# A change to a kernel

A Trainium2 kernel in Tile. Each change is traced through the code before it is run; then its result is given, and at the end why.

## The inputs

From the reference program:

~~~python
D_MODEL = 2048
BATCH = 1
SEQ = 512
DEPTH = 1
N_MIXERS = 4
PLE_DIM = 256
EPS = 1e-6
BLOCK = 128
SWA_HEADS = 32
SWA_KV_HEADS = 4
SWA_HEAD_DIM = 64
SWA_GROUP = SWA_HEADS // SWA_KV_HEADS
SWA_WIDTH = SWA_HEADS * SWA_HEAD_DIM
SWA_KV_WIDTH = SWA_KV_HEADS * SWA_HEAD_DIM
WINDOW = 128
REL_BUCKETS = 32
REL_MAX_DIST = 128
CONV_WIDTH = D_MODEL
CONV_TAPS = 3
SSM_WIDTH = D_MODEL
SSM_GROUP = 16
SSM_STATE = 64
SSM_GROUPS = SSM_WIDTH // SSM_GROUP
DT_MIN = 1e-3
DT_MAX = 1e-1
FOX_HEADS = 32
FOX_HEAD_DIM = 64
FOX_WIDTH = FOX_HEADS * FOX_HEAD_DIM
kernel_name = 'hybrid_swa_conv_s5_fox_trunk'
~~~

The reference program's inputs, by name, type and shape:

~~~text
x: float32 [1, 512, 2048]
p: float32 [1, 1, 512, 256]
norm_g: float32 [1, 2048]
final_g: float32 [2048]
rel_bias: float32 [32, 32]
swa_w_in: float32 [1, 2048, 4608]
swa_w_out: float32 [1, 2048, 2048]
swa_sinks: float32 [1, 32]
conv_w_in: float32 [0, 2048, 8192]
conv_kernel: float32 [0, 3, 2048]
conv_w_out: float32 [0, 2048, 2048]
ssm_w_in: float32 [0, 2048, 4096]
ssm_lam_re: float32 [0, 128, 64]
ssm_lam_im: float32 [0, 128, 64]
ssm_log_dt: float32 [0, 128]
ssm_b_re: float32 [0, 128, 64, 16]
ssm_b_im: float32 [0, 128, 64, 16]
ssm_c_re: float32 [0, 128, 16, 64]
ssm_c_im: float32 [0, 128, 16, 64]
ssm_d: float32 [0, 2048]
ssm_w_glu: float32 [0, 2048, 4096]
ssm_b_glu: float32 [0, 4096]
ssm_w_out: float32 [0, 2048, 2048]
fox_w_in: float32 [0, 2048, 8192]
fox_w_fg: float32 [0, 2048, 32]
fox_b_fg: float32 [0, 32]
fox_w_out: float32 [0, 2048, 2048]
ple_proj: float32 [1, 256, 2048]
ple_norm: float32 [1, 2048]
ple_gate: float32 [1, 2048, 2048]
~~~

## The kernel

This version passes the check below. Parts that the changes do not touch are left out, as marked.

~~~python
from contextlib import ExitStack
from functools import partial as partial_of
import numpy as np
import concourse.bass as bass
import concourse.tile as tile
from concourse import mybir
from concourse._compat import with_exitstack
F32 = mybir.dt.float32
F32R = mybir.dt.float32r
AF = mybir.ActivationFunctionType
ALU = mybir.AluOpType
AX = mybir.AxisListType
PSUM = bass.MemoryType.PSUM
D = 2048
S = 512
P = 128
KC = D // P
NB = S // P
HEADS = 32
KVH = 4
HD = 64
PAIRS = HEADS // 2
TWOS = PAIRS // 2
HB = P // 2
UNITS = S // HB
QB = P // 4
KEYS = P + QB
BUCKETS = 32
MAX_DIST = 128
WINDOW = 128
PLE = 256
EPS = 1e-6
MASKED = -3.0e38
TOEP = 384
WARM = 24
XW = S + 1 + 768
def bucket_of(dist):
    exact = BUCKETS // 2
    d = np.maximum(dist, 1).astype(np.float32)
    large = exact + (
        np.log(d / exact) / np.log(MAX_DIST / exact) * (BUCKETS - exact)
    ).astype(np.int32)
    large = np.minimum(large, BUCKETS - 1)
    return np.where(dist < exact, dist, large).astype(np.int32)
@with_exitstack
def trunk_kernel(ctx: ExitStack, tc: tile.TileContext, a: dict):
    nc = tc.nc
    def pool(name, bufs=1, **kw):
        return ctx.enter_context(tc.tile_pool(name=name, bufs=bufs, **kw))
    ctx.enter_context(tc.manual_schedule(engines={mybir.EngineType.PE, mybir.EngineType.SP}))
    const = pool("const")
    psum = pool("psum", bufs=2, space=PSUM)
    banks_s = ExitStack()
    others = {"s": banks_s.enter_context(tc.tile_pool(name="psum_s", bufs=2, space=PSUM))}
    pn = const.tile([P, KC], F32, name="pn")
    whole = pool("whole", bufs=4)
    wpool = pool("wpool", bufs=3)
    acts = pool("acts", bufs=KC // 2)
    mid = ExitStack()
    more = mid.enter_context(tc.tile_pool(name="more", bufs=KC // 2))
    def quarter(name):
        return whole.tile([P, 4, S], F32, tag="quarter", name=name)
    def bank(name, tag):
        return others.get(tag, psum).tile([P, 512], F32, tag=tag, name=name)
    WE = 1024
    class Weights:
        def __init__(self, ahead):
            self.srcs, self.ahead, self.raw, self.made = [], ahead, [], []
            self.todo, self.asked, self.apart = [], 0, False
        def add(self, src):
            self.srcs.append(src)
        def load(self, upto):
            for i in range(len(self.raw), upto):
                self.raw.append(wpool.tile([P, WE], F32, tag="wraw", name=f"wraw{i}"))
                nc.sync.dma_start(self.raw[i], self.srcs[i])
        def _make(self, i):
            self.load(min(i + 2, len(self.srcs)))
            raw = self.raw[i]
            hi = wpool.tile([P, WE], F32R, tag="whi", name=f"whi{i}")
            lo = wpool.tile([P, WE], F32R, tag="wlo", name=f"wlo{i}")
            nc.scalar.copy(hi, raw)
            nc.vector.tensor_sub(lo, raw, hi.bitcast(F32))
            self.made.append(tuple(t.rearrange("p (k c) -> p k c", k=8) for t in (hi, lo)))
        def get(self, i):
            while self.asked <= min(i + self.ahead, len(self.srcs) - 1):
                self.todo.append(partial_of(self._make, self.asked))
                self.asked += 1
            while self.todo and not (self.apart and i < len(self.made)):
                self.todo.pop(0)()
            return self.made[i]
    W = Weights(ahead=2)
    def mm3(ps, sh, sl, mh, ml, first, last, more=False):
        nc.tensor.matmul(ps, sh, mh, start=first, stop=False, skip_group_check=more)
        nc.tensor.matmul(ps, sh, ml, start=False, stop=False, skip_group_check=more)
        nc.tensor.matmul(ps, sl, mh, start=False, stop=last, skip_group_check=more)
    sinkb = const.tile([P, TWOS], F32, name="sinkb")
    warm = const.tile([P, 1], F32, tag="one", name="warm")
    nc.vector.memset(warm, 1.0)
    nc.scalar.activation(warm, warm, AF.Sqrt)
    ones = nc.const_aps.tensor(1.0, [P, P], mybir.dt.bfloat16)
    warm_ps = bank("warm_ps", "o")
    for _ in range(WARM):
        nc.tensor.matmul(warm_ps[:, :P], ones, ones, start=True, stop=True)
    xh, xl = [], []
    q_ps = {t: bank(f"qps{t}", "p") for t in range(2)}
    blank = quarter("blank")[:, 0, : P // 2]
    nc.vector.memset(blank, 0.0)
    zeros = blank.bitcast(mybir.dt.bfloat16)
    row_of_ones = nc.const_aps.tensor(1.0, [P, S], mybir.dt.bfloat16)
    for t in range(2):
        nc.tensor.matmul(q_ps[t], zeros, row_of_ones, start=True, stop=False, skip_group_check=True)
    kt_ps = [bank(f"ktps{t}", "s") for t in range(2)]
    v_ps = [bank(f"vps{t}", "ttoo"[t]) for t in range(NB)]
    rstd1 = const.tile([P, NB], F32, name="rstd1")
    ssq1 = const.tile([P, NB], F32, tag="sums", name="ssq1")
    def run(gen):
        for _ in gen:
            pass
    def rsqrt_mean(out, ssq, n, nm):
        w = out.shape[-1]
        of = nm if w == 1 else "r"
        ms, rt, y, t = (
            const.tile([P, 1 if w == 1 else NB], F32, tag=f"{v}_{of}", name=f"{v}_{nm}")[:, :w]
# ... lines 124 to 141 left out
    for kind, c in kinds:
        for n in range(2):
            W.add(a["w_gate_in" if kind == "g" else "w_q"][c][:, n * WE : (n + 1) * WE])
    kvq = mid.enter_context(tc.tile_pool(name="kvq", bufs=1))
    rb = kvq.tile([P, S], F32, name="rb")
    pre = ExitStack()
    start_pool = pre.enter_context(tc.tile_pool(name="start", bufs=3))
    front = ExitStack()
    for k in range(KC):
# ... lines 151 to 156 left out
        both = start_pool.tile([P, 2 * 768], F32R, tag="w0s", name=f"w0s{k}")
        high_at, low_at = {512: 0, 0: 256, 256: 512}, {256: 768, 0: 1024, 512: 1280}
        def part_of(at, c, n=256):
            return both[:, at[c] : at[c] + n]
        def two_of(at):
            return both[:, min(at[0], at[256]) : max(at[0], at[256]) + 256].rearrange("p (n c) -> p n c", n=2)
        half = S // 2
        xw = start_pool.tile([P, XW], F32, tag="xw", name=f"xw{k}")
        parts = {0: (0, 2 * half + 1, XW), 1: (0, 3 * half + 1, XW)}.get(k, (0, XW))
        for c0, c1 in zip(parts, parts[1:]):
            nc.sync.dma_start(xw[:, c0:c1], a["first"][k][:, c0:c1])
        xr = xw[:, : 2 * (2 * half + 1)].rearrange("p (n c) -> p n c", n=2)[:, :, :half]
        g1 = xw[:, half : half + 1]
        w_at = {512: half + 1, 0: 3 * half + 1, 256: 4 * half + 1}
        room = acts if k < KC // 2 else more
        h = room.tile([P, S], F32R, tag="ah", name=f"xh{k}")
        l = room.tile([P, S], F32R, tag="al", name=f"xl{k}")
        h2, l2 = (v.rearrange("p (n c) -> p n c", n=2) for v in (h, l))
        def high(n=slice(0, 2)):
            nc.scalar.mul(h2[:, n], xr[:, n], g1)
        def low(n=slice(0, 2)):
            nc.vector.scalar_tensor_tensor(
                out=l2[:, n], in0=xr[:, n], scalar=g1, in1=h2[:, n].bitcast(F32), op0=ALU.mult, op1=ALU.subtract
            )
        def weights(c, n, cast):
            src = xw[:, w_at[c] : w_at[c] + n]
            to, rest = part_of(high_at, c, n), part_of(low_at, c) if n == 256 else two_of(low_at)[:, ::-1]
            cast(to, src)
            if n > 256:
                src, to = src.rearrange("p (n c) -> p n c", n=2), two_of(high_at)
            nc.vector.tensor_sub(rest, src, to.bitcast(F32))
        if k == 0:
            first, second = slice(0, 1), slice(1, 2)
# ... lines 190 to 224 left out
        for t in range(2):
            mm3(kt_ps[t], kh[t], kl[t], h, l, f, e)
        for part in "hl" if f else "lh":
            for t in range(NB):
                c = slice(t * P, (t + 1) * P)
                if part == "h":
                    nc.tensor.matmul(v_ps[t], h[:, c], part_of(high_at, 256, 512), start=f, stop=e, skip_group_check=True)
                else:
# ... lines 233 to 235 left out
        if 3 <= k < 3 + NB:
            t = k - 3
            xn = quarter(f"xn{t}").rearrange("p k t -> p (k t)")
            nc.sync.dma_start(xn, a["x"][t * P : (t + 1) * P, :])
            nc.scalar.activation(xn, xn, AF.Square, accum_out=ssq1[:, t : t + 1])
        if k == 9:
            run(rsqrt_mean(rstd1, ssq1, D, "r1"))
            rdram = tc.dram_tile([NB, P], F32, name="rdram")
            nc.gpsimd.dma_start(rdram.rearrange("t p -> p t"), rstd1)
            nc.gpsimd.dma_start(rb, rdram.rearrange("t p -> (t p)").partition_broadcast(P))
        if k == 10:
            for h in range(4):
                nc.sync.dma_start(sinkb[QB * h : QB * h + QB], a["sinks"][h].partition_broadcast(QB))
            nc.sync.dma_start(pn, a["ple_norm"])
    W.load(3)
    W.get(0)
    Q = {}
    def evac_q(c, ps, to=None):
        to = ps if to is None else to
        d, u = divmod(c, 2)
        if u == 0:
            Q[d] = kvq.tile([P, S // QB, 4, QB], F32R, tag="q", name=f"q{d}", bufs=2)
        halves = slice(0, 64), slice(64, 128)
        def scaled():
            nc.vector.scalar_tensor_tensor(out=to, in0=ps, scalar=HD ** -0.5, in1=rb, op0=ALU.mult, op1=ALU.mult)
        def split(low):
            for e in range(2):
                src = to[halves[e]].rearrange("p (s q) -> p s q", q=QB)
                hi, lo = Q[d][halves[e], :, 2 * u + e], Q[d][halves[1 - e], :, 2 * u + e]
                if low:
                    nc.vector.tensor_sub(lo, src, hi.bitcast(F32))
                else:
                    nc.scalar.copy(hi, src)
        return scaled, partial_of(split, False), partial_of(split, True)
    during = ExitStack()
# ... lines 271 to 276 left out
    first_q = [evac_q(c, q_ps[c], misc[:, 3 * c]) for c in range(2)]
    for part in (first_q[0][0], first_q[1][0], *first_q[0][1:], *first_q[1][1:]):
        part()
    both_kt = kvq.tile([P, 2, S], F32, name="kt")
    kt = [both_kt[:, t] for t in range(2)]
    K = {}
    def make_key(h):
        t, e = divmod(h, 2)
        k = K[h] = kvq.tile([P, S // QB, 2, QB], F32R, tag="k", name=f"k{h}", bufs=2)
        same = slice(64 * e, 64 * e + 64)
        def part(low):
            src = kt[t][same].rearrange("p (j k) -> p j k", k=QB)
            for o in (slice(0, 64), slice(64, 128)):
                if low:
                    nc.vector.tensor_sub(k[o, :, 1], src, k[same, :, 0].bitcast(F32))
                else:
                    nc.scalar.copy(k[o, :, 0], src)
        return partial_of(part, False), partial_of(part, True)
    heads = lambda v: v.rearrange("p (h d) -> p h d", h=KVH)
    V = [kvq.tile([P, KVH, 2, HD], F32R, name=f"V{t}") for t in range(NB)]
    def split(dst, v):
        return (
            lambda: nc.scalar.copy(dst[:, :, 0, :], heads(v)),
            lambda: nc.vector.tensor_sub(dst[:, :, 1, :], heads(v), dst[:, :, 0, :].bitcast(F32)),
        )
    nc.vector.tensor_mul(kt[0], kt_ps[0], rb)
    for part in make_key(0):
        part()
    nc.vector.tensor_mul(kt[1], kt_ps[1], rb)
    full = quarter("values").rearrange("p k (t c) -> p (k t) c", t=2)
    values = [full[:, t] for t in range(NB)]
    for t in range(NB):
# ... lines 309 to 311 left out
        )
    for part in split(V[0], values[0]):
        part()
    relb, tvec = misc[:HEADS, 1, :BUCKETS], misc[:HEADS, 2, :TOEP]
    nc.gpsimd.dma_start(relb, a["rel"])
    nc.gpsimd.memset(tvec, MASKED)
    exact = BUCKETS // 2
    bk = bucket_of(np.arange(WINDOW))
    nc.gpsimd.tensor_copy(tvec[:, P - 1 : P - 1 + exact], relb[:, :exact])
    for b in range(exact, BUCKETS):
        d = np.nonzero(bk == b)[0]
        if len(d):
            lo, n = P - 1 + int(d.min()), len(d)
            nc.gpsimd.tensor_copy(tvec[:, lo : lo + n], relb[:, b : b + 1].to_broadcast([HEADS, n]))
    tdram = tc.dram_tile([HEADS, TOEP], F32, name="tdram")
    nc.gpsimd.dma_start(tdram, tvec)
    pre.close()
    banks_s.close()
    spsum = mid.enter_context(tc.tile_pool(name="psum_w", bufs=1, space=PSUM))
    operands = mid.enter_context(tc.tile_pool(name="operands", bufs=1, reuse_waits="tile"))
    apool = mid.enter_context(tc.tile_pool(name="attn", bufs=1, reuse_waits="tile"))
    U, T, PT, O, gates, biases = {}, {}, {}, {}, {}, {}
    DV = operands.tile([P, NB - 1, 2, KVH * 2 * HD], F32R, name="DV")
    twice = operands.tile([P, KVH * 2 * HD], F32R, name="twice")
    def spread_first():
        src = V[0][:HB].rearrange("p h l d -> p (h l d)").bitcast(F32)
        for o in range(2):
            nc.sync.dma_start(twice[HB * o : HB * o + HB].bitcast(F32), src)
    diffs = {}
    def make_diff(n):
        if n == 1:
            diffs["all"] = quarter("diffs").rearrange("p k t -> p (k t)")
        w = KVH * HD
        v = values[0] if n == 3 else diffs["all"][:, 3 * S + (n - 1) * w : 3 * S + n * w]
        lower, upper = slice(0, HB), slice(HB, P)
        nc.gpsimd.tensor_sub(v[lower], values[n][lower], values[n - 1][lower])
        nc.gpsimd.tensor_sub(v[upper], values[n - 1][upper], values[n][upper])
        dst = diffs["all"][:, (n - 1) * S : n * S].bitcast(F32R)
        diffs[n] = split(dst.rearrange("p (h l d) -> p h l d", h=KVH, l=2), v)
    def spread_diff(n):
        src = diffs["all"][:, (n - 1) * S : n * S]
        for b in range(2):
            for o in range(2):
                nc.sync.dma_start(DV[HB * o : HB * o + HB, n - 1, b].bitcast(F32), src[HB * b : HB * b + HB])
    def first_chores(i, step):
        if step == 0 and i < NB - 1:
            make_diff(i + 1)
        if step == 0 and i == 1:
            spread_first()
        if step and 1 <= i < NB:
            diffs[i][step - 1]()
        if step == 2 and 1 <= i - 1 < NB:
            spread_diff(i - 1)
        if step and 1 <= i - 2 < NB:
            split(V[i - 2], values[i - 2])[step - 1]()
    def load_bias(d):
        biases[d] = apool.tile([P, KEYS], F32, tag="bias", name=f"bias{d}", bufs=2)
        for h in range(4):
            src = bass.AP(
                tensor=tdram.tensor, offset=tdram.offset + (4 * d + h) * TOEP + P - QB, ap=[[1, QB], [1, KEYS]]
            )
            nc.sync.dma_start(biases[d][QB * h : QB * h + QB], src)
    def scores(i):
        d, g = divmod(i, UNITS)
        if g == 4 and d + 1 < TWOS:
            load_bias(d + 1)
        of_keys = K[d // 2].rearrange("p j l k -> p (j l k)")
        s_ps = spsum.tile([P, 2, S], F32, tag="w", name=f"s{i}")
        number = [min(2 * g + u + 1, 5) * QB for u in range(2)]
        for u in range(2):
            first, n = max(2 * g + u - 4, 0), number[u]
            st = Q[d][:, 2 * g + u].rearrange("p h q -> p (h q)")
            nc.tensor.matmul(s_ps[:, u, : 2 * n], st, of_keys[:, first * 2 * QB : (first * QB + n) * 2], start=True, stop=True)
        W = KEYS + 2
        t = apool.tile([P, 2, W], F32, tag="t", name=f"t{i}", bufs=3)
        at = t[:, 0, 0:1]
        def two(of, stride, n):
            return bass.AP(tensor=at.tensor, offset=at.offset + of, ap=[at.ap[0], [stride, 2], [1, n]])
        def by_block(out, u, n):
            of = s_ps[:, u, : 2 * n].rearrange("p (j l k) -> p l j k", l=2, k=QB)
            return out.rearrange("p (j k) -> p j k", k=QB), of[:, 0], of[:, 1]
        late = QB if g >= 2 else 0
        seen = [t[:, 0, 0 : P + 1], t[:, 1, 1 + late : P + 2 + late] if late else t[:, 1, 0 : P + 1]]
        near = P if g else HB
# ... lines 396 to 398 left out
        pr = [t[:, u, 1 + late * u : 1 + late * u + near] for u in range(2)]
        nc.gpsimd.tensor_copy(two(0, W + W - 1 if late else W, 1), sinkb[:, d : d + 1].unsqueeze(1).to_broadcast([P, 2, 1]))
        for u, n in enumerate(number):
            if n < near:
                nc.gpsimd.memset(t[:, u, 1 + n : 1 + near], MASKED)
        yield
        bias = biases[d][:, ::-1]
        if g < 2:
            for u, n in enumerate(number):
                blocks_of, high, low = by_block(t[:, u, 1 : 1 + n], u, n)
                nc.vector.tensor_add(blocks_of, high, bias[:, KEYS - n :].rearrange("p (j k) -> p j k", k=QB))
            for u, n in enumerate(number):
                blocks_of, high, low = by_block(t[:, u, 1 : 1 + n], u, n)
                nc.vector.tensor_add(blocks_of, low, blocks_of)
        else:
            x = t[:, :, 1 : 1 + KEYS].rearrange("p u (j k) -> p u j k", k=QB)
            of = s_ps[:, :, : 2 * KEYS].rearrange("p u (j l k) -> p u l j k", l=2, k=QB)
            spread = bias.rearrange("p (j k) -> p j k", k=QB).unsqueeze(1).to_broadcast([P, 2, KEYS // QB, QB])
            nc.vector.tensor_add(x, of[:, :, 0], spread)
            nc.vector.tensor_add(x, of[:, :, 1], x)
            nc.vector.tensor_max(two(1, W + P, QB), t[:, :, 1 : 1 + QB], t[:, :, 1 + P : 1 + KEYS])
        sm = apool.tile([P, 24], F32, tag="sm", name=f"sm{i}", bufs=4)
        nc.vector.tensor_reduce(sm[:, 0:2], both, axis=AX.X, op=ALU.max, negate=True)
        yield
        for u in range(2):
            su = seen[u]
            nc.scalar.activation(su, su, AF.Exp, bias=sm[:, u : u + 1], accum_out=sm[:, 2 + u : 3 + u])
        yield
        nc.vector.reciprocal(sm[:, 4:6], sm[:, 2:4])
        yield
        for u in range(2):
            nc.scalar.mul(pr[u], pr[u], sm[:, 4 + u : 5 + u])
        yield
        a, v = divmod(i, 2)
        if not v:
            T[a] = operands.tile([P, 512], F32, tag="turned", name=f"turned{a}", bufs=2)
        to = T[a].rearrange("p (j v u q) -> p v u j q", j=4, v=2, u=2)[:, v]
        for u in range(2):
            out, src = to[:, u], pr[u].rearrange("p (j q) -> p j q", q=QB)
            if g == 0:
                out = to[:, 1, 2 * u : 2 * u + 2]
            if late and (g + u) % 2:
                out, src = (w.rearrange("p (x y) q -> p x y q", x=2) for w in (out, src))
                out = out[:, ::-1]
            nc.vector.transpose(out, src)
    apart_of, back = {}, {}
    def within(v, a):
        return v[:, :, QB if a % (UNITS // 2) == 0 else 0 :]
    def send(a):
        apart_of[a] = tc.dram_tile([P, 512], F32, name=f"turned_of{a}")
        nc.scalar.dma_start(*(within(v.rearrange("p (j x) -> p j x", j=4), a) for v in (apart_of[a], T.pop(a))))
    def fetch(a):
        back[a] = operands.tile([P, 512], F32, tag="back", name=f"back{a}", bufs=2)
        src = apart_of.pop(a).rearrange("(h k) (j x) -> j k h x", h=4, j=4)
        for j in range(4):
            to = back[a][QB * j : QB * j + QB].rearrange("p (h x) -> p h x", h=4)
            nc.sync.dma_start(within(to, a), within(src[j], a))
    def turn(i):
        g = i % UNITS
        a, v = divmod(i, 2)
        src = back[a].rearrange("p (h v x) -> p v h x", h=4, v=2)[:, v]
        r = operands.tile([P, 2, 256], F32R, tag="r", name=f"r{i}", bufs=2)
        if g == 0:
            rh, rl = (r[:, l].rearrange("p (h u q) -> p u h q", h=4, u=2) for l in range(2))
            src = src[:, :, QB:]
            lower, upper = slice(0, HB), slice(HB, P)
            nc.scalar.copy(rh[lower, 0], src[lower])
            nc.scalar.copy(rl[upper, 1], src[upper])
            nc.vector.tensor_sub(rh[upper, 0], src[lower], rh[lower, 0].bitcast(F32))
            nc.vector.tensor_sub(rh[upper, 1], src[upper], rl[upper, 1].bitcast(F32))
            nc.scalar.copy(rh[lower, 1], rl[upper, 1].bitcast(F32))
        else:
            rh, rl = (r[:, l].rearrange("p (h x) -> p h x", h=4) for l in range(2))
            nc.scalar.copy(rh, src)
            nc.vector.tensor_sub(rl, src, rh.bitcast(F32))
        yield
        own = None
        if g >= 2:
            own = operands.tile([P, 2, 256], F32R, tag="own", name=f"own{i}", bufs=2)
            rows = slice(0, P) if g % 2 else slice(0, HB)
            flat = lambda v: v[rows].rearrange("p l (u q) -> p (l u) q", q=HB)
            sign = -1 if g % 2 else 1
            nc.gpsimd.affine_select(
                out=flat(own), in_=flat(r).bitcast(F32), pattern=[[0, 8], [sign, HB]], compare_op=ALU.is_ge, fill=0.0,
                base=-HB - 1 if g % 2 else 0, channel_multiplier=-sign,
            )
        PT[i] = (r, own)
        yield
        if own is not None:
            here, there = slice(HB, P), slice(0, HB)
            if g % 2 == 0:
                here, there = there, here
            nc.scalar.copy(own[there, 0], own[here, 1].bitcast(F32))
    def weigh(i):
        d, g = divmod(i, UNITS)
        n, b = divmod(g, 2)
        kv = d // 2
        r, own = PT.pop(i)
        if g == 0:
            U[d] = both_kt if d == 6 else apool.tile([P, 2, S], F32, tag="u", name=f"u{d}", bufs=2)
# ... lines 499 to 505 left out
        for low in range(2 if g else 0):
            nc.tensor.matmul(out, first, r[:, low], start=low == 0, stop=own is None and low == 1)
        if own is not None:
            nc.tensor.matmul(
# ... lines 510 to 512 left out
        if b:
            dst = U[d][:, :, n * P : (n + 1) * P].rearrange("p u (b q) -> p b u q", b=2)
            lower, upper = slice(0, 64), slice(64, 128)
            tmp = apool.tile([P, 2, 2, HB], F32, tag="tmp", name=f"tmp_{i}", bufs=1)
            for e, (o, x) in enumerate(((lower, upper), (upper, lower))):
                nc.scalar.copy(tmp[o], ops[x, :, :, e, :])
            for e, o in enumerate((lower, upper)):
                nc.vector.tensor_add(dst[o], ops[o, :, :, e, :], tmp[o])
        if g == UNITS - 1:
            for c in (2 * d, 2 * d + 1):
                weighed.add(c)
# ... lines 524 to 527 left out
    def gate_value(c):
        src = gates[c // 4][:, c % 4, :]
        nc.vector.scalar_tensor_tensor(
            out=src, in0=src, scalar=0.5, in1=U[c // 2][:, c % 2], op0=ALU.mult, op1=ALU.mult
        )
    def open_gate(c, ps):
        x = gates[c // 4][:, c % 4, :]
        def opened():
            nc.vector.scalar_tensor_tensor(out=x, in0=ps, scalar=1.0, in1=x, op0=ALU.add, op1=ALU.mult)
            open_gates.add(c)
            if c in weighed:
                idle.append(partial_of(gate_value, c))
        return (
            lambda: nc.vector.tensor_mul(x, ps, rb),
            lambda: nc.scalar.activation(ps, x, AF.Tanh, scale=0.5),
            opened,
        )
    def blk(t):
        return slice(t * P, (t + 1) * P)
    rooms = []
    ORDER_OUT, ORDER_PLE = (1, 7, 6, 5, 3, 2, 4), (1, 7, 2, 6, 5, 3, 4)
    summed, copies, adds = {}, [], []
    def block(nm, r, c, jj, m):
        r = r if nm == "w_out" else 3 - r
        return a[nm][2 * (c - 1) + jj, 4 * (r - 1) + m]
    SUMS = [("w_out", 7), ("w_out", 5), ("w_out", 6), ("w_out", 4), ("ple_gate", 7), ("ple_gate", 5)]
    BASE = {7: (1, 2), 5: (1, 1), 6: 7, 4: 6}
    MORE = {7: (2, 2), 5: (1, 2), 6: (1, 1), 4: (2, 1)}
    for nm, p in SUMS:
        for jj in range(2):
            for m in range(4):
                t = summed[nm, p, jj, m] = tc.dram_tile([P, WE], F32, name=f"{nm}_{p}_{jj}_{m}")
                copies.append((t, block(nm, *BASE[p], jj, m) if p in (7, 5) else summed[nm, BASE[p], jj, m]))
                adds.append((t, block(nm, *MORE[p], jj, m)))
    for m in range(4):
        summed["ple_gate", 6, 1, m] = tc.dram_tile([P, WE], F32, name=f"ple_gate_6_1_{m}")
    SUM_STEPS = 2 * len(copies) + 6
    SUMS_EARLY = 16
    def sum_weights(i):
        if i % 2 == 0 and i // 2 < len(copies):
            nc.sync.dma_start(*copies[i // 2])
        elif i % 2 == 1 and 0 <= i // 2 - 3 < len(adds):
            nc.gpsimd.dma_start(*adds[i // 2 - 3], accum_op=ALU.add, max_dma_last_dim=8192)
    class Pieces:
        def __init__(self):
            self.specs, self.base, self.made, self.grown, self.due = [], {}, {}, {}, []
        def add(self, kind, srcs, key=None):
            self.specs.append((kind, srcs, key))
        def _prepare(self, i):
            kind, src, key = self.specs[i]
            if kind in ("grow", "again"):
                t = self.grown[key]
                if kind == "grow":
                    nc.gpsimd.dma_start(t, src, accum_op=ALU.add)
                else:
                    nc.gpsimd.dma_start(t, src)
            else:
                if kind == "seed":
                    t = self.grown[key] = rooms[0].tile([P, WE], F32, tag="grown", name=f"grown{i}", bufs=8)
                else:
                    self.raws += 1
                    if far_from <= i < far_to:
                        t = rooms[0].tile([P, WE], F32, tag="grown", name=f"braw{i}", bufs=8)
                    elif rooms and i >= far_to and self.raws % 4 == 0:
                        t = rooms[0].tile([P, WE], F32, tag="fourth", name=f"braw{i}")
                    else:
                        t = wpool.tile([P, WE], F32, tag="wraw", name=f"braw{i}")
                nc.sync.dma_start(t, src)
            self.base[i] = t
        def _split(self, i):
            raw = self.base.pop(i)
            hi = wpool.tile([P, WE], F32R, tag="whi", name=f"bhi{i}")
            lo = wpool.tile([P, WE], F32R, tag="wlo", name=f"blo{i}")
            n = raw.shape[-1]
            nc.scalar.copy(hi[:, :n], raw)
            nc.vector.tensor_sub(lo[:, :n], raw, hi[:, :n].bitcast(F32))
            self.made[i] = tuple([t[:, :512], t[:, 512:]] for t in (hi, lo))
        def split_last(self, k, hi, lo):
            i = len(self.specs) - 8 + k
            raw = self.base.pop(i)
            nc.scalar.copy(hi, raw)
            nc.vector.tensor_sub(lo, raw, hi.bitcast(F32))
            self.made[i] = tuple([t[:, :512], t[:, 512:]] for t in (hi, lo))
        done = raws = 0
        def ahead(self, i):
            last = len(self.specs) - 9
            for n in range(max(i, 0), min(i + 6, last) + 1):
                kind = self.specs[n][0]
                if n not in self.base and n >= self.done and kind not in ("grow", "again", "emb") and (kind == "seed" or n <= i + (5 if far_from <= n < far_to else 4 if i >= far_to else 3)):
                    self._prepare(n)
            first = at_ple[ORDER_PLE[0], 0][0] - 4
            if first <= i < first + 4 and seeds[i - first] not in self.base:
                self._prepare(seeds[i - first])
            while self.done <= min(i + 2, last):
                self._split(self.done)
                self.done += 1
        def get(self, i):
            self.ahead(i)
            key = self.specs[i][2]
            if key is not None:
                n = next((n for n in range(i + 1, len(self.specs)) if self.specs[n][2] == key), None)
                if n is not None:
                    self.due.append((i + (2 if self.specs[i][0] == "seed" else 3), n))
                    self.due.sort()
            while self.due and self.due[0][0] <= i:
                self._prepare(self.due.pop(0)[1])
            return self.made.pop(i)
    B = Pieces()
    def add_stage(nm, order):
        at = {}
        for p in order:
            for jj in range(2):
                at[p, jj] = []
                for m in range(4):
# ... lines 642 to 647 left out
                    kind = "one" if p not in growing else "seed" if p == growing[0] else "grow"
                    if kind == "grow" and (nm, p, jj, m) in summed:
                        kind = "again"
                    B.add(kind, src, (nm, jj, m) if p in growing else None)
                    if nm == "w_out" and (p, jj, m) in EMBED_AT:
                        at.setdefault("embed", []).append(len(B.specs))
                        B.add("emb", None)
        return at
    EMBEDS = {
        (6, 1): [(1, 1)], (5, 0): [(5, 0)], (5, 1): [(5, 1)], (3, 0): [(3, 0)], (3, 1): [(3, 1)],
    }
    EMBED_AT = [
# ... lines 660 to 665 left out
    class Forms:
        def __init__(self, quarters, nm):
            self.q, self.nm, self.made = quarters, nm, {}
        def steps(self, p):
            self.made[p] = []
            for h in range(2):
# ... lines 672 to 681 left out
                for n in range(2):
                    v = src[:, 2 * n : 2 * n + 2]
                    fh = acts.tile([P, 2, 256], F32R, tag="ah", name=f"fh{self.nm}{p}_{h}{n}")
                    fl = acts.tile([P, 2, 256], F32R, tag="al", name=f"fl{self.nm}{p}_{h}{n}")
# ... lines 686 to 697 left out
    def projections():
        parts = {}
        for m, (kind, c) in enumerate(kinds):
            while any(v in chores for v in parts.get(m - 2, ())):
                chores.pop(0)()
            ps = bank(f"{kind}ps{c}", "p")
            for k in range(KC):
                if m == len(kinds) - 1 and k % 8 == 0:
                    B.ahead(k // 8 - 2)
                if m == len(kinds) - 1 and 2 <= k:
                    next(first_form, None)
                wh, wl = W.get(2 * m + k // 8)
                mm3(ps, wh[:, k % 8, :], wl[:, k % 8, :], xh[k], xl[k], k == 0, k == KC - 1)
                if k == KC - 1:
                    if kind == "g" and c % 4 == 0:
                        gates[c // 4] = quarter(f"gate{c // 4}")
                    parts[m] = (evac_q if kind == "q" else open_gate)(c, ps)
                    chores.extend(parts[m])
                yield
    proj = projections()
    load_bias(0)
    W.apart = True
    for n in range(KC):
        next(proj)
        if n % 4 == 3 and W.todo:
            W.todo.pop(0)()
    blocks = TWOS * UNITS
    def sums_in(i):
        if i == 0:
            return range(0, SUMS_EARLY, 2)
        if i < 4:
            return range(4 * i + 3, min(4 * i + 7, SUMS_EARLY), 2)
        n, of = SUM_STEPS - SUMS_EARLY, blocks
        return range(SUMS_EARLY + (i - 4) * n // of, SUMS_EARLY + (i - 3) * n // of)
    left = KC * (len(kinds) - 1)
    def some(of, n=1):
        for _ in range(min(n, len(of))):
            of.pop(0)()
    softmax = iter(())
    total = left
    turned = iter(())
    for i in range(blocks + 8):
        before, softmax = softmax, scores(i) if i < blocks else iter(())
        value = weigh(i - 8) if 8 <= i else iter(())
        next(value, None)
        next(softmax, None)
        next(turned, None)
        next(before, None)
        next(softmax, None)
        first_chores(i, 0)
        if i in (6, 20, 36):
            idle.extend(make_key(1 + i // 16))
        share = total * (i + 1) // (blocks + 7) - total * i // (blocks + 7) if i < blocks + 7 else 0
        left -= share
        for n in range(max(share, 6)):
            if n < share:
                next(proj)
            if n == 4 and i % 2 == 0 and 2 <= i <= blocks + 0:
                send((i - 2) // 2)
            if n == 2 and i % 2 == 0 and 4 <= i <= blocks + 2:
                fetch((i - 4) // 2)
            if n == 2:
                next(turned, None)
            if n == 1:
                next(before, None)
            if n == 2:
                next(value, None)
            if n == 0:
                some(W.todo)
            if n in (0, 4):
                first_chores(i, 1 + n // 4)
                some(chores or idle)
            if n == 2 and len(chores) > 1:
                some(chores)
            if n == 3:
                next(softmax, None)
            if n == 5:
                next(softmax, None)
            if n == 2:
                turned = turn(i - 6) if 6 <= i < blocks + 6 else iter(())
                next(turned, None)
        if i < blocks + 4:
            for n in sums_in(i):
                sum_weights(n)
    for _ in proj:
        pass
    while chores or idle:
        some(chores or idle)
    during.close()
    mid.close()
    others["s"] = pool("psum_s2", space=PSUM, bufs=2, reuse_waits="tile")
    late = pool("late", reuse_waits="tile")
    rooms.append(late)
    x1s = late.tile([P, 4, NB, 512], F32, name="x1s")
    x1 = [x1s[:, j] for j in range(4)]
    ssq2 = const.tile([P, NB, 4], F32, name="ssq2")
    ssq3 = const.tile([P, NB, 5], F32, name="ssq3")
    chain = {}
    def banks(p, jj, nm):
        if p in (6, 5, 3):
            return chain[jj]
        tag = "sp"[jj] if p not in (7, 2) else "to"[jj]
        ps = [bank(f"{nm}{p}_{jj}_{tb}", tag) for tb in range(2)]
        if p == 1:
            chain[jj] = ps
        return ps
    later = []
    def some_later(parts):
        for _ in range(-(-len(later) // parts)):
            later.pop(0)()
    def unit(p, jj, at, forms, todo, between=lambda m, ps: None):
        ps = banks(p, jj, forms.nm)
        f = forms.made[p]
        first = p not in (6, 5, 3)
        for m in range(4):
            bh, bl = B.get(at[p, jj][m])
            for kk in range(2):
                k = 2 * m + kk
                fh, fl = f[m]
                for tb in range(2):
                    mm3(ps[tb], fh[:, kk, blk(tb)], fl[:, kk, blk(tb)], bh[kk], bl[kk], first and k == 0, k == 7, not first)
            some_later(4 - m)
            todo()
            between(m, ps)
        return ps
    def load_x(j, queue):
        queue.dma_start(x1[j], a["x"].rearrange("(t p) d -> p t d", p=P)[:, :, j * 512 : (j + 1) * 512])
    def partial(nm):
        return late.tile([P, 2, 2, 512], F32, tag="partial", name=nm, bufs=3)
# ... lines 827 to 830 left out
    ROOT_AT = (6, 0, 2), (6, 1, 0)
    def squares(t, j):
        nc.scalar.activation(s2[:, 1, t % 2], x1[j][:, t, :], AF.Square, accum_out=ssq2[:, t, j : j + 1])
    hT, swapped = {}, {}
    SQ = P // 4
    apart, gathered = {}, {}
    def turn_blocks(j, th):
# ... lines 838 to 840 left out
        else:
            t = late.tile([P, WE], F32, tag="e", name=f"blocks{j}_{th}", bufs=2)
        to = t.rearrange("p (a k t q) -> p t k a q", a=4, k=4, t=2)
        for tb in range(2):
            assert not missing[j, 2 * th + tb]
            src = x1[j][:, 2 * th + tb, :].rearrange("p (k a q) -> p k a q", k=4, a=4)
            nc.vector.transpose(to[:, tb], src)
        apart[j, th] = tc.dram_tile([P, WE], F32, name=f"apart{j}_{th}")
        nc.gpsimd.dma_start(apart[j, th], t)
    def gather_blocks(j, th):
        src = apart[j, th].rearrange("(b i) (a x) -> a i b x", b=4, a=4)
        room = s1[:, j % 2] if not th else s7[:, 0 if j == 1 else j % 2] if j != 0 else s2[:, 0]
        to = gathered[j, th] = room.rearrange("p n c -> p (n c)")
        for quad in range(4):
            nc.gpsimd.dma_start(to[SQ * quad : SQ * quad + SQ].rearrange("p (b x) -> p b x", b=4), src[quad])
    def scale_turned(j, th):
        if j not in hT:
            hT[j] = swapped[(j + 2) % 4] = quarter(f"hT{j}")
        src = gathered[j, th].rearrange("p (b k t q) -> p k b t q", b=4, k=4, t=2)
        for n in range(4):
            to = hT[j][:, n, th * 256 : th * 256 + 256].rearrange("p (t b q) -> p b t q", t=2, b=4)
            nc.scalar.mul(to, src[:, n], pn[:, 4 * j + n : 4 * j + n + 1])
    turns_at = {
        (2, 0, 0): [(turn_blocks, 2, 0)], (2, 0, 1): [(turn_blocks, 3, 0)],
# ... lines 865 to 874 left out
    def turns_due(at):
        for part, j, th in turns_at.get(at, ()):
            part(j, th)
    ple_forms = Forms(swapped, "g")
    ple_first = ple_forms.steps(1)
    missing = {(j, t): {(0, 0): 2, (1, 0): 3, (0, 1): 1, (1, 1): 2}[t // 2, j // 2] for j in range(4) for t in range(NB)}
    def add_to_x(j, t, sign, ps):
        xt = x1[j][:, t, :]
        if sign > 0:
            nc.vector.tensor_add(xt, ps, xt)
        else:
            nc.vector.tensor_sub(xt, xt, ps)
        missing[j, t] -= 1
        if not missing[j, t]:
            if j >= 2 and t >= 2:
                squares(t, j)
            else:
                squares_due.append(partial_of(squares, t, j))
    embeds = {
        (c, jj): tc.dram_tile([P, 2, 512], F32, name=f"embeds{c}_{jj}") for c in (1, 5, 3, 4) for jj in range(2)
    }
    class Embedding:
        def __init__(self, at):
            self.at, self.done = at, 0
            flat = lambda v: v.rearrange("p a b c -> p (a b c)")
            v1, v7 = flat(s1), flat(s7)
            self.b1, self.b4, self.b5 = v7[:, :512], v7[:, 512:WE], v7[:, WE:]
            self.b2, self.b3 = v1[:, :WE], v1[:, WE:]
            self.p = s2[:, 0]
            self.forms, self.X, self.temp = {}, {}, {}
            self.next = 0
        def src(self, r, c, jj):
            return a["ple_proj"][(r - 1) * P : r * P, (2 * (c - 1) + jj) * 512 : (2 * (c - 1) + jj + 1) * 512]
        def left(self):
            self.left_of = late.tile([P, 2, 512], F32, tag="spare", name="left_of")
        def prepare(self, step):
            b1, b4, b5 = self.b1, self.b4, self.b5
            (b20, b21), (b30, b31) = ((v[:, :512], v[:, 512:]) for v in (self.b2, self.b3))
            b50, b51 = b5[:, :512], b5[:, 512:]
            load = nc.sync.dma_start
            add = partial_of(nc.gpsimd.dma_start, accum_op=ALU.add)
            src = self.src
            if step == "p":
# ... lines 918 to 946 left out
        def make_forms(self):
            r = self.p
            high, low = (late.tile([P, WE], F32R, tag="e", name=f"p_{v}", bufs=2) for v in ("high", "low"))
            rest = late.tile([P, D], F32R, tag="fg", name="p_rest")
            (a11, a21), (a12, a22) = ((r[:, k, :256], r[:, k, 256:]) for k in range(2))
            at = {
                1: (rest[:, WE : WE + 256], rest[:, WE + 256 : WE + 512]),
                24: (high[:, :512], low[:, :512]), 75: (high[:, 512:], low[:, 512:]), 63: (rest[:, :512], rest[:, 512:WE]),
            }
            self.forms[1] = at[1]
# ... lines 957 to 959 left out
            def split(q, v):
                fh, fl = at[q]
                nc.scalar.copy(fh, v)
                nc.vector.tensor_sub(fl, v, fh.bitcast(F32))
# ... lines 964 to 975 left out
        def times(self, q, piece, half, banks, first=False):
            fh, fl = self.forms[q]
            (bh, bl) = (v[half] for v in piece)
            for tb in range(2):
                mm3(banks[tb], fh[:, blk(tb)], fl[:, blk(tb)], bh, bl, first, True, True)
        def bank_pair(self, name, tag):
            return [bank(f"{name}{self.done}_{tb}", tag) for tb in range(2)]
        def room(self, c):
            return late.tile([P, 2, 512], F32, tag="grown", name=f"made{c}_{self.done}", bufs=8)
        def keep(self, c, jj, fill, to=None):
            to = self.room(c) if to is None else to
            for tb in range(2):
                fill(to[:, tb], tb)
            nc.gpsimd.dma_start(embeds[c, jj], to)
        def slot(self):
            k = self.done
# ... lines 992 to 995 left out
            if k in (4, 8):
                self.times(4, piece, 0, self.Z)
                self.keep(4, jj if k == 8 else 0, lambda to, tb: nc.scalar.copy(to, self.Z[tb]))
            if k in (0, 4):
                self.X = self.bank_pair("eX", "t")
# ... lines 1001 to 1004 left out
            elif k in (1, 5):
                self.times(2, piece, 0, self.O)
                self.times(6, piece, 1, self.X)
                self.keep(1, jj, lambda to, tb: nc.scalar.copy(to, self.O[tb]))
                self.Y = self.bank_pair("eY", "o")
                for tb in range(2):
# ... lines 1011 to 1019 left out
            elif k in (3, 7):
                self.W = self.bank_pair("eW", "o")
                self.times(5, piece, 0, self.W, True)
                self.keep(5, jj, lambda to, tb: nc.vector.tensor_add(to, self.W[tb], self.left_of[:, tb]))
                self.keep(3, jj, lambda to, tb: nc.vector.tensor_add(to, self.W[tb], to), self.upper)
                self.Z = self.bank_pair("eZ", "o")
# ... lines 1026 to 1033 left out
    def add_y(p, jj, tb, ps):
        c11, c12, c21, c22 = ((2 * v + jj, 2 * u + tb) for u in range(2) for v in range(2))
        whither = {
            1: [(c11, -1)], 2: [(c11, 1)], 7: [(c22, 1), (c21, -1)], 6: [(c21, -1)], 5: [(c22, 1)], 3: [(c12, 1)],
            4: [(c21, 1)],
        }[p]
        for (j, t), sign in whither:
            add_to_x(j, t, sign, ps)
# ... lines 1042 to 1045 left out
    waiting = {(7, 0): (1, 0), (6, 0): (1, 1)}
    held = {}
    fg = None
    last_out = ExitStack()
    for n, p in enumerate(ORDER_OUT):
# ... lines 1051 to 1057 left out
        for jj in range(2):
            later.extend(held.pop(waiting.get((p, jj)), ()))
            calls = iter(range(4))
            def between(m, ps):
                if (p, jj, m) in EMBED_AT:
                    embedding.slot()
# ... lines 1064 to 1097 left out
    power = const.tile([P, NB], F32, name="power")
    nc.gpsimd.memset(power, -0.5)
    def power_of_mean(out, ssq, nm):
        w = out.shape[-1]
        ms = const.tile([P, NB], F32, tag="ms_r", name=f"ms_{nm}")[:, :w]
        nc.vector.tensor_scalar(ms, ssq, 1.0 / D, EPS, op0=ALU.mult, op1=ALU.add)
        yield
        nc.gpsimd.tensor_tensor(out, ms, power[:, :w], op=ALU.pow)
    rstd2 = const.tile([P, NB], F32, name="rstd2")
    ss2 = const.tile([P, NB], F32, tag="sums", name="ss2")
    done = {t: 0 for t in range(NB)}
    embed_of = {}
    def load_embeds(c, jj):
        t = embed_of[c, jj] = late.tile([P, 2, 512], F32, tag="e", name=f"e{c}_{jj}", bufs=2)
        nc.sync.dma_start(t, embeds[c, jj])
    def embeds_for(of, which):
        return {t: embed_of[of, which][:, t % 2] for t in ((2, 3) if of == 5 else (0, 1))}
# ... lines 1115 to 1142 left out
    def gain(j):
        return fg[:, j * 512 : (j + 1) * 512]
    def by_gain(t, j):
        nc.vector.tensor_mul(x1[j][:, t, :], x1[j][:, t, :], gain(j))
    def store(t, j):
        nc.sync.dma_start(a["out"][t * P : (t + 1) * P, j * 512 : (j + 1) * 512], x1[j][:, t, :])
    def row(t, j, yn):
        xt = x1[j][:, t, :]
        nc.vector.scalar_tensor_tensor(out=xt, in0=xt, scalar=yn, in1=gain(j), op0=ALU.mult, op1=ALU.mult)
# ... lines 1152 to 1171 left out
    def gate_later(*v):
        zs = gate(*v)
        steps = [[partial_of(next, z, None) for z in zs] for _ in range(4 if v[0] == "sum" else 3)]
        if v[0] in (5, 3, "sum"):
            moved.append(steps.pop())
        if v[0] == "sum":
            moves.extend(steps.pop())
        if v[:2] == (5, 0):
            steps.insert(0, [lambda: None])
        later[:0] = [step for of in steps for step in of]
# ... lines 1182 to 1186 left out
    def open_bank(jj, tb, tag, c=slice(0, 512)):
        ps = opened[jj, tb, c.start] = bank(f"open{jj}_{tb}_{c.start}", tag)
        nc.scalar.mul(ps[:, c], s2[:, jj, tb, c], -1.0)
# ... lines 1190 to 1192 left out
    def split_last(k):
        if k % 2 == 0:
            rooms4[k // 2] = quarter(f"last{k}").rearrange("p k t -> p (k t)").bitcast(F32R)
        tag = {"tag": "grown", "bufs": 8} if k else {"tag": "spare"}
        lo = late.tile([P, WE], F32R, name=f"low{k}", **tag)
        B.split_last(k, rooms4[k // 2][:, k % 2 * WE : (k % 2 + 1) * WE], lo)
    for n, p in enumerate(ORDER_PLE[:-1]):
# ... lines 1200 to 1207 left out
        for jj in range(2):
            calls = iter(range(4))
            def todo():
# ... lines 1211 to 1222 left out
                if (p, jj, step) == (3, 1, 0):
                    fg = late.tile([P, D], F32, tag="fg", name="fg")
# ... lines 1225 to 1251 left out
            def between(m, ps):
                if (p, m) == (7, 3):
                    gate(p, jj, ps, None)
                if (p, jj, m) == (6, 1, 1):
                    later.append(partial_of(gate_later, "sum", 0, None, embeds_for(1, 0)))
# ... lines 1257 to 1273 left out
    def block(jj, tb, c=slice(0, 512), share=1.0):
        ps = opened[jj, tb, c.start]
        for k in range(8):
            fh, fl = f[k // 2]
            bh, bl = B.made[at_ple[4, jj][k // 2]]
            mm3(
                ps[:, c], fh[:, k % 2, blk(tb)], fl[:, k % 2, blk(tb)], bh[k % 2][:, c], bl[k % 2][:, c],
                False, k == 7, True,
            )
        return gated(2 + tb, jj, ps[:, c], s2[:, jj, tb, c], embed_of[4, jj][:, tb], c, share)
# ... lines 1284 to 1292 left out
    yn2 = const.tile([P, 3], F32, name="yn2")
    ssum = const.tile([P, 3], F32, name="ssum")
    nc.gpsimd.memset(power[:, 3:], 0.5)
    def rows_by_gain(t):
        for j in (2, 3):
            row(t, j, yn2[:, t : t + 1])
            store(t, j)
    def rows_by_root(t, js):
        for j in js:
            nc.scalar.mul(x1[j][:, t, :], x1[j][:, t, :], yn2[:, t : t + 1])
            store(t, j)
# ... lines 1304 to 1343 left out
    base, yn = (const.tile([P, 1], F32, name=f"{v}_3") for v in ("base", "yn"))
# ... lines 1345 to 1360 left out
    def scaled(x):
        nc.vector.tensor_scalar_mul(x, x, yn)
    xs = [x1[j][:, 3, :] for j in range(4)]
    def scaled_by_gain(x, c):
        nc.vector.scalar_tensor_tensor(out=x, in0=x, scalar=yn, in1=gain(1)[:, c], op0=ALU.mult, op1=ALU.mult)
# ... lines 1366 to 1378 left out
    tiles = lambda v: f(v.reshape(KC, P, -1, P).transpose(2, 1, 0, 3).reshape(-1, P, KC * P))
# ... lines 1380 to 1407 left out
def kernel(**inputs):
# ... lines 1409 to 1412 left out
    for name, v in laid_out(inputs).items():
        arrays[f"in_{name}"] = v
        aps[name] = nc.dram_tensor(f"in_{name}", v.shape, mybir.dt.from_np(v.dtype), kind="ExternalInput").ap()
    aps["out"] = nc.dram_tensor("out_0", (S, D), F32, kind="ExternalOutput").ap()
# ... lines 1417 to 1421 left out
~~~

## The check

Each version is built for the chip and then run in the instruction-level simulator with its race detector on. The run must end, and the outputs must be finite and agree with the reference within bounds. A version can fail by a data race, a semaphore race, a deadlock, NaN or inf, wrong values, a read of memory that it has not written, or a refusal by the build. The simulator fills memory that was never written with NaN and refuses most reads of bytes that still belong to an earlier tile. Tile gives a tile its slot at its first write; tiles of one tag take their slots in the order in which the code first writes them, while other ready work may be reordered; a deadlock over slots is found when the kernel is built.

## Change 1, to the kernel above

~~~diff
--- before.py
+++ after.py
@@ -76,8 +76,7 @@
         def _make(self, i):
             self.load(min(i + 2, len(self.srcs)))
             raw = self.raw[i]
-            hi = wpool.tile([P, WE], F32R, tag="whi", name=f"whi{i}")
-            lo = wpool.tile([P, WE], F32R, tag="wlo", name=f"wlo{i}")
+            hi, lo = (wpool.tile([P, WE], F32R, tag=f"w{v}", name=f"w{v}{i}", bufs=2) for v in ("hi", "lo"))
             nc.scalar.copy(hi, raw)
             nc.vector.tensor_sub(lo, raw, hi.bitcast(F32))
             self.made.append(tuple(t.rearrange("p (k c) -> p k c", k=8) for t in (hi, lo)))
@@ -429,10 +428,10 @@
         for u in range(2):
             nc.scalar.mul(pr[u], pr[u], sm[:, 4 + u : 5 + u])
         yield
-        a, v = divmod(i, 2)
+        a, v = divmod(i, 4)
         if not v:
-            T[a] = operands.tile([P, 512], F32, tag="turned", name=f"turned{a}", bufs=2)
-        to = T[a].rearrange("p (j v u q) -> p v u j q", j=4, v=2, u=2)[:, v]
+            T[a] = wpool.tile([P, WE], F32R, tag="third" + ("hi", "lo")[a % 2], name=f"turned{a}", bufs=1).bitcast(F32)
+        to = T[a].rearrange("p (j v u q) -> p v u j q", j=4, v=4, u=2)[:, v]
         for u in range(2):
             out, src = to[:, u], pr[u].rearrange("p (j q) -> p j q", q=QB)
             if g == 0:
@@ -441,22 +440,23 @@
                 out, src = (w.rearrange("p (x y) q -> p x y q", x=2) for w in (out, src))
                 out = out[:, ::-1]
             nc.vector.transpose(out, src)
-    apart_of, back = {}, {}
-    def within(v, a):
-        return v[:, :, QB if a % (UNITS // 2) == 0 else 0 :]
-    def send(a):
-        apart_of[a] = tc.dram_tile([P, 512], F32, name=f"turned_of{a}")
-        nc.scalar.dma_start(*(within(v.rearrange("p (j x) -> p j x", j=4), a) for v in (apart_of[a], T.pop(a))))
-    def fetch(a):
-        back[a] = operands.tile([P, 512], F32, tag="back", name=f"back{a}", bufs=2)
-        src = apart_of.pop(a).rearrange("(h k) (j x) -> j k h x", h=4, j=4)
-        for j in range(4):
-            to = back[a][QB * j : QB * j + QB].rearrange("p (h x) -> p h x", h=4)
-            nc.sync.dma_start(within(to, a), within(src[j], a))
+    back = {}
+    def blocks_of(a):
+        back[a] = operands.tile([P, 1024], F32, tag="back", name=f"back{a}", bufs=2)
+        skip = QB if a % (UNITS // 4) == 0 else 0
+        part = lambda t, x, y: t[QB * x : QB * x + QB].rearrange("p (h x) -> p h x", h=4)[:, y, skip:]
+        return [(part(back[a], (h + by) % 4, h), part(T[a], h, (h + by) % 4)) for by in range(4) for h in range(4)]
+    def move(a):
+        parts = blocks_of(a)
+        for to, src in parts[4:]:
+            nc.sync.dma_start(to, src)
+        for to, src in parts[:4]:
+            nc.gpsimd.tensor_copy(to, src)
+        T.pop(a)
     def turn(i):
         g = i % UNITS
-        a, v = divmod(i, 2)
-        src = back[a].rearrange("p (h v x) -> p v h x", h=4, v=2)[:, v]
+        a, v = divmod(i, 4)
+        src = back[a].rearrange("p (h v x) -> p v h x", h=4, v=4)[:, v]
         r = operands.tile([P, 2, 256], F32R, tag="r", name=f"r{i}", bufs=2)
         if g == 0:
             rh, rl = (r[:, l].rearrange("p (h u q) -> p u h q", h=4, u=2) for l in range(2))
@@ -596,8 +596,8 @@
             self.base[i] = t
         def _split(self, i):
             raw = self.base.pop(i)
-            hi = wpool.tile([P, WE], F32R, tag="whi", name=f"bhi{i}")
-            lo = wpool.tile([P, WE], F32R, tag="wlo", name=f"blo{i}")
+            tag, bufs = ("third", 1) if i % 3 == 2 else ("w", 2)
+            hi, lo = (wpool.tile([P, WE], F32R, tag=tag + v, name=f"b{v}{i}", bufs=bufs) for v in ("hi", "lo"))
             n = raw.shape[-1]
             nc.scalar.copy(hi[:, :n], raw)
             nc.vector.tensor_sub(lo[:, :n], raw, hi[:, :n].bitcast(F32))
@@ -752,10 +752,8 @@
         for n in range(max(share, 6)):
             if n < share:
                 next(proj)
-            if n == 4 and i % 2 == 0 and 2 <= i <= blocks + 0:
-                send((i - 2) // 2)
-            if n == 2 and i % 2 == 0 and 4 <= i <= blocks + 2:
-                fetch((i - 4) // 2)
+            if n == 2 and i % 4 == 0 and 4 <= i <= blocks + 0:
+                move((i - 4) // 4)
             if n == 2:
                 next(turned, None)
             if n == 1:
~~~

### Trace

1. The hunks in order.
 - `Weights._make`: tags `whi` and `wlo` fall from `wpool`'s 3 slots to `bufs=2`.
 - `scores`, tail: `T[a]` now covers four units, `[P, 1024]`, in `wpool` tags `thirdhi` (even a) and `thirdlo` (odd a), one slot each, seen as F32.
 - `send`/`fetch`/`within` and the DRAM bounce go. `blocks_of`/`move` come in: 12 SP DMAs and 4 GpSimd copies from `T[a]` to `back[a]`, now `[P, 1024]`.
 - `turn`: reads `back[a]` with `v=4`.
 - `Pieces._split`: pieces with `i % 3 == 2` use `thirdhi`/`thirdlo`, the others `whi`/`wlo` with 2.
 - Main loop: `move((i - 4) // 4)` at n == 2 for i = 4, 8, ..., 64.

2. Space. Each `[P, 1024]` F32 tile takes 4096 bytes per partition. `wpool` held 3 `whi` and 3 `wlo`; it now holds 2 + 1 of each, the same 24576 bytes. `operands` held `turned` 2 x 2048 and `back` 2 x 2048, 8192 bytes; now `back` alone is 2 x 4096 = 8192. Growth is zero.

3. Are all four units in `T[a]` before `move(a)` reads it? For unit i, iteration i runs `scores` to its first yield, then again before the n loop, then n == 3 (Exp) and n == 5 (reciprocal). In iteration i+1, `next(before, None)` gives the multiplication and the call at n == 1 gives `nc.vector.transpose(out, src)`. Unit 3 is therefore turned at iteration 4, n == 1, and `move(0)` follows at n == 2. A middle trip, a = 7: unit 31 at iteration 32, n == 1, then move. Last, a = 15: unit 63 at iteration 64, n == 1, `scores` iterator still held as `before`; `i <= blocks + 0` admits 64. The loop makes at least 6 trips through `max(share, 6)`, so n == 2 always occurs.

4. Does the permutation match the old bounce? The old one gave back[32j+k, h, x] = T[32h+k, j, x]. The new destination is `part(back[a], (h + by) % 4, h)` and the source `part(T[a], h, (h + by) % 4)`. With j = (h+by)%4 that is the same equation, and by, h in 0..3 reach all 16 pairs once. Destination and source views are both [32, 256 - skip]. For `by == 0` source and destination sit on the same 32 partitions, so the GpSimd copy stays in its lanes; both are SBUF, which it may access. The other 12 cross partitions by DMA, each side taking partitions from dim 0.

5. Could never-written bytes be copied? Within one j the 256 columns are (v, u, q). At g == 0, `out = to[:, 1, 2 * u : 2 * u + 2]` fills u-slot 1 for j 0..3 and leaves u-slot 0 empty, the first 32 columns at v = 0. Eight units per d give g == 0 exactly when a is even, and `a % (UNITS // 4) == 0` is a % 2 == 0, so `skip` is 32 there. For g == 1, `number` is 96 and 128 and the memset to `MASKED` fills up to `near` = 128, so all j are written. Odd a holds g = 4..7, full. On the reading side `turn` at g == 0 takes v = 0 and `src[:, :, QB:]`, leaving the same hole alone; v = 1..3 are whole.

6. Lifetimes. `turn(i - 6)` starts at n == 2, so unit 4a is read at iteration 4a+6 and unit 4a+3 at 4a+9, both after the move at 4a+4. `back[a+2]` is written at 4a+12, by which time the last read of `back[a]` is traced. `T[a+2]` reuses `T[a]`'s slot with a first write at iteration 4a+9, after `move(a)`. Do the GpSimd copies and DMAs race with the transposes? They go through tracked tiles, and Tile makes the semaphores; the bitcast stays a view of the tile. Nothing is hand-synchronised here.

7. Two weight slots with `ahead=2`: can this lock? `W.get(0)` with `apart` False makes pieces 0, 1 and 2. `whi2` now needs `whi0` freed, which needs the m = 0, k = 0..7 matmuls, written later. Those need a `p` bank, still held by `q_ps[0]` until `first_q[0][0]` runs on VectorE, which is written after the subtraction into `wlo2`. If ScalarE and VectorE were held to code order, that would be a cycle.

8. The line that decides is `manual_schedule(engines={mybir.EngineType.PE, mybir.EngineType.SP})`: for pieces 0, 1 and 2 only those two keep code order. ScalarE and VectorE work that is ready may go before a write waiting for its slot, so `first_q` passes `wlo2`, the bank frees, the matmuls run, and `whi0` frees. `first_q` needs `rb`, traced at k == 9, and the bank's own matmuls, none behind piece 2.

9. Does an SP instruction stand in front of something the slot release needs? `_make(2)` issues raw3, which needs raw0, read only by `_make(0)`: free. `_make(3)` at n = 11 issues raw4, needing `_make(1)`: free. `_make(4)`, queued by `get(2)` after all of m = 0 is traced, issues raw5 needing `_make(2)`, which needs only the k = 0..7 matmuls before it. In general `_make(i+2)` issues raw(i+3), waiting for `_make(i)`, waiting for matmuls of i-2, all earlier on PE. The hi/lo write itself waits for matmuls of i, which need only pieces up to i. No circle closes. `move` on SP likewise waits for transposes of units already scored on PE.

10. The handover to `B`. `B.ahead(-2)` at the last m, k == 0 splits piece 0 into a `w` slot; is `_make(L-1)` traced first, or would piece 0 take its place? `get(L-3)` queues it eight projection steps earlier. Loops hold about 6 or 7 trips (kinds partly not shown, so the exact share is approximate), and each n == 0 pops one entry after its `next(proj)`; one such trip falls inside eight steps and arrivals are slower than pops. Piece 0 then waits for L-2 (last read at k = 7), piece 1 for L-1. PE needs neither before finishing m.

11. Piece 2 goes to `thirdhi`/`thirdlo` at `B.get(0)`, after the loop; their last holders are T[14] and T[15], moved at iterations 60 and 64. After that pieces 0,1,3,4,6,7 alternate in two slots and 2,5,8 in the third: each piece succeeds i-3, exactly the reuse distance of three slots. `self.done` rises by one, so no index is skipped; `emb` pieces pass through the same `_split`. The body of `slot` is partly left out and its reads cannot be checked, but their distance is unchanged.

12. Names: `scores` assigns its own local `blocks_of`, so the outer function does not collide. No printed line still calls `send`, `fetch` or `within`. The lambda `part` is used at once with `skip` and `a` of that call.

13. Dtypes. `T[a]` is allocated F32R and bitcast to F32, so the transpose output, copies and DMAs are all F32 to F32; SP casts nothing, which the Trainium skill requires of its queue.

14. Weighing: no fault survives. The riskiest new access is the write of `whi2`/`wlo2` into slots whose release lies ahead in the code; it closes through `manual_schedule` leaving ScalarE and VectorE free to reorder. If this fails, a slot deadlock at build is the likeliest form. The forecast is a pass.

Verdict before the run: it passes the check (chance of passing: 79 in 100).

### Result

The version deadlocked.

~~~text
DeadlockException: Deadlock detected!
Tile whi12_1471 (needed by I-1473, InstTensorCopy from kernel.py::80) is waiting for a slot of tag 'whi' of pool 'wpool' (bufs=2); all of that tag's slots are held by whi10_1338, whi11_1407.
If the tiles on a line above must be live at the same time, raise bufs= for their tag or give some of them another tag.
  line 1415, in kernel: with tile.TileContext(nc) as tc, tc.manual_schedule(engines={mybir.EngineType.PE}):
~~~

## Trying a fix

The message names tag `whi` of `wpool` with `bufs=2`: `whi12_1471`, needed by I-1473, waits while `whi10_1338` and `whi11_1407` hold both slots. With `ahead=2`, `get(10)` at m = 5, k = 0 queues `_make(12)`. Its copy needs `whi10` released, so it needs all matmuls of m = 5, k = 0..7, most of them traced later. With three slots piece 12 followed piece 9, already fully read. The change's `bufs=2` in `_make` made this a forward wait; steps 7 to 9 allowed it. Which later instruction closes the circle is likely hidden in left-out lines. Two slots need one piece ahead, so each waits only for earlier matmuls. The handover must match: `B.ahead(-2)` at k = 0 would otherwise put `bhi0` before the last weight piece. Restoring a third slot would undo the sharing.

~~~diff
--- before.py
+++ after.py
@@ -88,5 +88,5 @@
                 self.todo.pop(0)()
             return self.made[i]
-    W = Weights(ahead=2)
+    W = Weights(ahead=1)
     def mm3(ps, sh, sl, mh, ml, first, last, more=False):
         nc.tensor.matmul(ps, sh, mh, start=first, stop=False, skip_group_check=more)
@@ -703,9 +703,9 @@
             ps = bank(f"{kind}ps{c}", "p")
             for k in range(KC):
-                if m == len(kinds) - 1 and k % 8 == 0:
-                    B.ahead(k // 8 - 2)
                 if m == len(kinds) - 1 and 2 <= k:
                     next(first_form, None)
                 wh, wl = W.get(2 * m + k // 8)
+                if m == len(kinds) - 1 and k == 8:
+                    B.ahead(-2)
                 mm3(ps, wh[:, k % 8, :], wl[:, k % 8, :], xh[k], xl[k], k == 0, k == KC - 1)
                 if k == KC - 1:
~~~

Piece i+1 now waits only for piece i-1, whose matmuls are already traced. At the last m, k = 8, `bhi0` follows the last weight piece and waits for the half already read; pieces 1 and 2 are split in `B.get(0)`, after the loop. Raw loads still find released slots, since `braw3` follows the split of piece 0. No space is added. The remaining risk is a left-out line relying on the earlier handover, or a fault in `move` that the deadlock hid. Chance of passing: 77 in 100.

The patched version passed the check.

The run confirms that the deadlock is gone; the patched version was not run on a chip. The patch cures the fault and gives up one weight piece of lookahead. "The handover must match" is stronger than the run shows: with `B.ahead` left where it was, `bhi0` would come before the last weight piece and `bhi1`, split at k = 8, would wait for reads written after it, but no printed line shows that a circle closes there. Its need is unproven; it also splits the first pieces of `B` later. The closing link, "likely hidden in left-out lines", was a guess.

## Why change 1 failed

The rule comes from the message, with the edge from the code: a tag's live tiles must not fill its slots while the release lies behind the waiter and something ahead of that release needs work that the wait holds up. Before the change the third slot protected these lines. The edge alone is not enough: it already stood at `whi2` to `whi4`, and the build got past them.

On a chip. The build stops while the instructions are being ordered, so no program exists and nothing reaches a chip.

The trace in hindsight. Steps 7 to 9 found the right slot edge, and step 9 wrongly cleared it for every later piece. Step 8 rested on "ScalarE and VectorE work that is ready may go before a write waiting for its slot", tested only on `first_q` at `whi2`. That instance held, since the build reached later pieces. Step 9 then generalised: "waits for matmuls of i, which need only pieces up to i. No circle closes."

That counts only the projection's own inputs. PE keeps code order, so the score and `weigh` matmuls interleaved by the main loop also stand ahead of piece i's last reads, and they need ScalarE, VectorE and GpSimd results. `value = weigh(i - 8) if 8 <= i` shows a new chain joining PE mid-run; no step ran a projection trip there by hand.

The printed distance was enough to warn: `ahead=2` keeps pieces i, i+1 and i+2 wanted at once, against two slots. Step 11 made that count for `Pieces` (reuse distance three), but in `Weights` the shortage was argued away. Step 14's "no fault survives" rests on that argument and is false. The patched version passes with one piece ahead, which bears out the edge; which instruction closes the cycle is not shown by any run.

To carry over. When a tag's `bufs` drops, compare it with the prefetch distance: if piece i+ahead is traced before piece i's last reads, `bufs` should be at least ahead + 1, or every instruction interleaved on the in-order PE before those reads has to be followed, not only the reader's own operands.
